# A change to a kernel

A Trainium2 kernel in raw Bass for eight cores. Each change is traced through the code before it is run; then its result is given, and at the end why.

## The inputs

From the reference program:

~~~python
D_MODEL = 1024
BATCH = 1
SEQ = 512
DEPTH = 1
MEM_LEN = 256
HEAD_DIM = 64
N_FOX_HEADS = (D_MODEL // 2) // HEAD_DIM
N_MOBA_HEADS = (D_MODEL // 2) // HEAD_DIM
FOX_WIDTH = N_FOX_HEADS * HEAD_DIM
MOBA_WIDTH = N_MOBA_HEADS * HEAD_DIM
MIX_WIDTH = FOX_WIDTH + MOBA_WIDTH
IN_COLS = 3 * FOX_WIDTH + N_FOX_HEADS + 3 * MOBA_WIDTH
FOX_Q_BLOCK = 128
MOBA_BLOCK = 256
MOBA_TOP_K = 3
MOBA_Q_BLOCK = 32
N_CROSS_HEADS = 4
CROSS_HEAD_DIM = D_MODEL // N_CROSS_HEADS
D_FF = 128 * (-(-(8 * D_MODEL // 3) // 128))
CONV_WIDTH = 3
EPS = 1e-6
kernel_name = "hymba_fox_moba_convffn_layer"
_drawn_inputs = setup_inputs
def setup_inputs(seed: int = 0) -> dict:
    key = jax.random.key(seed)
    ks = jax.random.split(key, 24)
    f32 = jnp.float32
    nrm = lambda k, shape, s: jax.random.normal(k, shape, f32) * s
    gain = lambda k, shape: 1.0 + 0.02 * jax.random.normal(k, shape, f32)
    L = DEPTH
    return {
        "x": jax.random.normal(ks[0], (BATCH, SEQ, D_MODEL), f32),
        "mem": jax.random.normal(ks[1], (BATCH, MEM_LEN, D_MODEL), f32),
        "g_mix": gain(ks[2], (L, D_MODEL)),
        "w_in": nrm(ks[3], (L, D_MODEL, IN_COLS), D_MODEL ** -0.5),
        "b_forget": 3.0 + 0.5 * jax.random.normal(ks[4], (L, N_FOX_HEADS), f32),
        "g_fox": gain(ks[5], (L, FOX_WIDTH)),
        "g_moba": gain(ks[6], (L, MOBA_WIDTH)),
        "w_out": nrm(ks[7], (L, MIX_WIDTH, D_MODEL), MIX_WIDTH ** -0.5),
        "g_cross": gain(ks[8], (L, D_MODEL)),
        "g_mem": gain(ks[9], (L, D_MODEL)),
        "w_q_mem": nrm(ks[10], (L, D_MODEL, D_MODEL), D_MODEL ** -0.5),
        "w_kv_mem": nrm(ks[11], (L, D_MODEL, 2 * D_MODEL), D_MODEL ** -0.5),
        "w_o_mem": nrm(ks[12], (L, D_MODEL, D_MODEL), D_MODEL ** -0.5),
        "g_ffn": gain(ks[13], (L, D_MODEL)),
        "w_up": nrm(ks[14], (L, D_MODEL, 2 * D_FF), D_MODEL ** -0.5),
        "conv_w": nrm(ks[15], (L, CONV_WIDTH, D_FF), CONV_WIDTH ** -0.5),
        "conv_b": nrm(ks[16], (L, D_FF), 0.02),
        "w_down": nrm(ks[17], (L, D_FF, D_MODEL), D_FF ** -0.5),
        "g_final": gain(ks[18], (D_MODEL,)),
    }
def setup_inputs(seed=0):
    import zlib
    import numpy as np
    out = dict(_drawn_inputs(seed))
    spreads = {}
    factors = {'g_fox': 5.136,
     'g_moba': 5.024,
     'g_cross': 8.0,
     'g_mem': 8.0,
     'g_ffn': 4.792,
     'conv_b': 7.341,
     'g_final': 2.907}
    for name, (base, spread) in spreads.items():
        noise = np.random.default_rng([zlib.crc32(name.encode()), seed]).standard_normal(out[name].shape)
        drawn = base * np.exp(spread * noise) if base else spread * noise
        out[name] = __import__('jax').numpy.asarray(drawn.astype(out[name].dtype))
    for name, factor in factors.items():
        out[name] = (out[name] * factor).astype(out[name].dtype)
    return out
~~~

## The kernel

This version passes the check below. Parts that the changes do not touch are left out, as marked.

~~~python
from contextlib import ExitStack, contextmanager
import numpy as np
import concourse.bass as bass
from concourse import mybir
F32 = mybir.dt.float32
F32R = mybir.dt.float32r
I32 = mybir.dt.int32
ALU = mybir.AluOpType
ACT = mybir.ActivationFunctionType
AX_X = mybir.AxisListType.X
P = 128
NCORES = 8
EPS = 1e-6
BIG = 1.0e30
FLT_MAX = 3.0e38
SEQ, D, MEM = 512, 1024, 256
HD = 64
NH = 8
GW = NH * HD
FF = 2816
TAPS = 3
NX, XD = 4, 256
OWN = SEQ // NCORES
CARRY = TAPS - 1
TOK = OWN + CARRY
KT, NT, MT, FT = D // P, SEQ // P, MEM // P, FF // P
NPAIR = GW // P
CH = 1024
NBLK = 6
LAST_F = FF - 512 * (NBLK - 1)
W_IN = 12
MEMK0 = 2 * W_IN
MEMV0 = MEMK0 + KT
WO0 = MEMV0 + 2
MEMV1 = WO0 + 8
WQ0 = MEMV1 + 2
MEMV2 = WQ0 + 8
XO0 = MEMV2 + 4
UP0 = XO0 + 8
DN0 = UP0 + 8 * (NBLK - 1) + 4
NW = DN0 + FT
KQ_ORDER = [[("K", 0), ("K", 1), ("K", 2)] + [("Q", j) for j in range(KT // 2)] + [("K", 3)],
            [("K", p) for p in range(NPAIR)] + [("Q", j) for j in range(KT // 2)]]
def kq_chunk(kind, g, i):
    return W_IN * g + KQ_ORDER[g].index((kind, i))
XO_ORDER = [(j, half) for j in range(NX - 2) for half in range(2)] + \
           [(j, half) for half in range(2) for j in (NX - 2, NX - 1)]
DN_J = FT // 2
DN_ORDER = [(j, half) for j in range(DN_J - 2) for half in range(2)] + \
           [(j, half) for half in range(2) for j in (DN_J - 2, DN_J - 1)]
DN_END = [(DN_J - 1, half) for half in range(2)]
def memv_chunk(c):
    return (MEMV0, MEMV1, MEMV2, MEMV2 + 2)[c]
CUT_CHUNKS = sorted({kq_chunk("K", g, p) for g in range(2) for p in range(NPAIR)} |
                    {W_IN * g + 8 + i for g in range(2) for i in range(4)} | set(range(MEMK0, MEMV0)) |
                    {memv_chunk(c) + i for c in range(4) for i in range(2)} |
                    {UP0 + 8 * b + kk for b in range(NBLK) for kk in range(4)})
DIRECT = set(range(NW)) - set(CUT_CHUNKS)
USE_ORDER = list(range(MEMV0)) + list(range(WO0, WO0 + 8)) + [MEMV0, MEMV0 + 1] + list(range(WQ0, WQ0 + 8)) + \
            [MEMV1, MEMV1 + 1] + list(range(MEMV2, MEMV2 + 2)) + list(range(XO0, XO0 + 4)) + \
            [MEMV2 + 2, MEMV2 + 3] + list(range(XO0 + 4, NW))
USED = [USE_ORDER.index(c) + 1 for c in range(NW)]
def ring_order():
    k3 = kq_chunk("K", 0, 3)
    order = [("xT", 0), ("w", 0)] + [("xT", i) for i in range(1, 4)] + \
            [("w", 1), ("xs", 0), ("xs", 1), ("w", 2), ("xs", 2), ("xs", 3), ("w", 3), ("w", 4), ("w", k3)]
    for c in [c for c in range(5, NW) if c != k3]:
        order += {W_IN + 2: [("ms", 0)], W_IN + 3: [("ms", 1)], W_IN + 4: [("mT", 0)], W_IN + 5: [("mT", 1)]}.get(c, [])
        order.append(("w", c))
    return order
RING = ring_order()
NRING = len(RING)
RPOS = {e: r for r, e in enumerate(RING)}
CUT = [e[0] in ("xT", "mT") or e[0] == "w" and e[1] not in DIRECT for e in RING]
HALVED = (("xT", 0), ("w", 0), ("xT", 1))
def pieces(e):
    return 2 if e[0] == "xT" or e == ("w", 0) else 1
SPLITS = [sum(cut * pieces(e) for e, cut in zip(RING[:r + 1], CUT)) for r in range(NRING)]
SPLITS[0] = SPLITS[1] = SPLITS[2]
ROUNDS = SPLITS
X_PIECE = [1, 3, 4, 5] + [SPLITS[RPOS[("xT", k // 2)]] - 1 + k % 2 for k in range(4, KT)]
W0_PIECE = [2, 6]
SQUARED = [sum(e[0] in ("xs", "ms") for e in RING[:r + 1]) for r in range(NRING)]
RAW = 8
HL = 4
OPENING = {("w", MEMV0 + 1): ("X", 2), ("w", WO0 + 1): ("T", 2), ("w", WO0 + 3): ("K", 4), ("w", WQ0 + 2): ("H", 8),
           ("w", MEMV2 + 2): ("V", 2), ("w", XO0 + 4): ("S", 1), ("w", UP0 + 4): ("G", 2), ("w", UP0 + 8): ("F", 2),
           ("w", UP0 + 16): ("M", 4)}
SLOT_KIND = ["R"] * RAW + [kind for kind, n in OPENING.values() for _ in range(n)]
SLOTS = len(SLOT_KIND)
FIRST_OF = {kind: e for e, (kind, _) in OPENING.items()}
def free_after(e):
    if e[0] != "w":
        return -1
    return USED[e[1]] + 0.5 if e[1] in DIRECT else USED[e[1]] - 3
def ring_slots():
    slots, uses, before = [], [], []
    free, last = {s: s - 2 * RAW for s in range(RAW)}, {}
    n = RAW
    for r, e in enumerate(RING):
        for s in range(n, n + OPENING.get(e, ("", 0))[1]):
            free[s], n = -1, s + 1
        s = min(free, key=lambda s: (free[s], s)) if r >= RPOS[("w", W_IN)] else r % RAW
        before.append(last.get(s))
        last[s] = r
        slots.append(s)
        uses.append(slots.count(s))
        free[s] = free_after(e)
        if SLOT_KIND[s] == "T":
            del free[s]
    return slots, uses, before
SLOT, USE, BEFORE = ring_slots()
def cut_slots():
    slots, last = {}, {}
    for i, c in enumerate(CUT_CHUNKS):
        slots[c] = i % HL
        last[c] = CUT_CHUNKS[i - HL] if i >= HL else None
    return slots, last
CUT_SLOT, CUT_BEFORE = cut_slots()
UNITS = []
for _g in range(2):
    UNITS += [("K", _g, p) for p in range(NPAIR)] + [("V", _g, 0, 0)]
    UNITS += [("V", _g, 0, i) for i in range(1, NT)] + [("V", _g, 1, i) for i in range(NT)]
UNITS += [("MK", m) for m in range(KT)]
UNITS += [("MV", c, i) for c in range(4) for i in range(MT)]
UPOS = {u: n for n, u in enumerate(UNITS)}
HI_UNITS = [sum(u[0] in ("K", "MK") for u in UNITS[:n + 1]) for n in range(len(UNITS))]
K_UNITS = [sum(u[0] in ("K", "MK") for u in UNITS[:n + 1]) for n in range(len(UNITS))]
def next_cut(c):
    return next((n for n in CUT_BEFORE if CUT_BEFORE[n] == c), None)
def last_chunk(u):
    if u[0] == "K":
        return kq_chunk(*u)
    if u[0] == "V" and u[3] == NT - 1:
        return W_IN * u[1] + 8 + 2 * u[2] + 1
    if u[0] == "MK":
        return MEMK0 + u[1]
    if u[0] == "MV" and u[2] == MT - 1:
        return memv_chunk(u[1]) + 1
    return None
PLAIN = [sum(last_chunk(u) is None for u in UNITS[:n + 1]) for n in range(len(UNITS))]
def first_steps():
    pe, ew, late = [], [], []
    seen = RPOS[("w", 2)]
    def cut_chunk(c):
        nonlocal seen
        for r in range(seen + 1, RPOS[("w", c)] + 1):
            if RING[r][0] != "w":
                ew.append(RING[r])
            elif RING[r][1] not in DIRECT:
                ew.append(("W", RING[r][1]))
        seen = max(seen, RPOS[("w", c)])
    def cut_after(c):
        n = next_cut(c)
        if n is not None and n < MEMV1:
            cut_chunk(n)
    def unit(u, chunks=()):
        pe.append(u)
        ew.append(u)
        for c in chunks:
            cut_after(c)
        if u[0] in ("K", "MK"):
            ew.append((u[0] + "L",) + u[1:])
        ew.extend(late)
        late.clear()
    def attend(*steps):
        for s in steps:
            pe.append(s)
            ew.append(s)
            if s[0] == "S":
                ew.append(("N", s[1]))
            if s[0] == "Y":
                late.append(("YS", s[1]))
    def group(g, tail):
        c0 = W_IN * g
        S, T, Y = (lambda t: ("S", 5 * g + t)), (lambda t: ("T", 5 * g + t)), (lambda p: ("Y", NPAIR * g + p))
        if g == 0:
            pe.extend([("K", 0, 1), ("K", 0, 2), ("RX",)] + [("Q", 0, j) for j in range(KT // 2)])
            ew.extend([("RX",), ("K", 0, 0), ("K", 0, 1), ("KL", 0, 0), ("KL", 0, 1)])
            cut_chunk(kq_chunk("K", 0, 3))
            ew.append(("K", 0, 2))
            cut_chunk(W_IN - 4)
            ew.append(("KL", 0, 2))
            cut_chunk(W_IN - 3)
            ew.extend([("C0",), ("QS", 0), ("C1",)])
            unit(("K", 0, 3))
        else:
            for p in range(NPAIR):
                if p >= 2:
                    cut_after(c0 + p)
                unit(("K", g, p))
                if p < len(tail):
                    attend(*tail[p])
                cut_after(c0 + p)
                if p == 2:
                    ew.append(("MN",))
            ew.append(("MS",))
            pe.extend([("Q", g, j) for j in range(KT // 2)])
            cut_after(c0 + 4)
            ew.append(("QS", g))
        ew.append(("QT", g))
        if g:
            cut_after(c0 + 5)
        unit(("V", g, 0, 0))
        if g == 0:
            ew.extend([("C2",), ("C3",)])
        steps = [[S(0)], [S(1)], [T(0), S(2)], [T(1)], [Y(0), S(3)], [T(2)], [T(3), S(4)], [Y(1), T(4)], [Y(2)], [Y(3)]]
        if g == 0:
            steps.insert(0, [])
        for n in range(2 * NT - 1):
            c, i = divmod(n + 1, NT)
            unit(("V", g, c, i), (c0 + 8 + 2 * c, c0 + 9 + 2 * c) if i == NT - 1 else ())
            if (g, n) == (1, 1):
                pe.append(("RM",))
                ew.append(("RM",))
            attend(*steps.pop(0))
            if (g, n) == (0, 0):
                cut_chunk(W_IN - 2)
                cut_chunk(W_IN - 1)
        return steps
    tail = group(1, group(0, []))
    tail = [[tail[0][0]], [tail[0][1]], tail[1], [], tail[2]]
    for m in range(KT):
        unit(("MK", m))
        if m < len(tail):
            attend(*tail[m])
        cut_after(MEMK0 + m)
        if m == KT - 1:
            pe.append(("YN",))
            ew.append(("YN",))
    return pe, ew
def hymba_layer(nc, stream, own, own_t, small, const, g_final, out):
    with ExitStack() as ctx:
        def sb(name, shape, dt=F32):
            return ctx.enter_context(nc.sbuf_tensor(name, shape, dt))
        def sem(name):
            return ctx.enter_context(nc.semaphore(name))
        bank = [ctx.enter_context(nc.psum_tensor(f"bank{b}", [P, 512], F32)) for b in range(8)]
        PJ, SC, PT, YB = bank[0:3], bank[3:5], bank[5:7], bank[7]
        @contextmanager
        def in_turn():
            with ExitStack() as turn_ctx:
                yield lambda name, shape, dt=F32: turn_ctx.enter_context(nc.sbuf_tensor(name, shape, dt))
        raw = sb("raw", [P, 6, CH])
        w_h, w_l = sb("w_h", [P, HL, CH], F32R), sb("w_l", [P, HL, CH], F32R)
        vec = sb("vec", [P, 193])
        cst = sb("cst", [P, 665 + OWN])
        ident = cst[:, 0:P]
        pos, pos_c, keep, ones = cst[:, 128:129], cst[:, 129:130], cst[:, 130:131], cst[:, 136:137]
        h = sb("h", [P, D])
        h_t = sb("h_t", [P, KT, TOK])
        xot = sb("xot", [P, KT, TOK])
        qx_h, qx_l = sb("qx_h", [P, KT, TOK], F32R), sb("qx_l", [P, KT, TOK], F32R)
        y_f = sb("y_f", [P, KT, TOK])
        sq = sb("sq", [P, KT, TOK])
        ones_row = y_f[0:NH, :, :].rearrange("p k t -> p (k t)")[:, 0:SEQ]
        y_sq, y_acc = sq[:, 0, :], sq[:, 1:3, :]
        ones_all = sb("ones_all", [P, P])
        r_q = sb("r_q", [P, TOK])
        nmax = sb("nmax", [P, 4])
        CLOW, CPACK = 32, 48
        ZLOW = 32
        def carried(t, d, hh):
            return t[d, :, 2 * hh:2 * hh + 2]
        def carried_low(t, d, hh):
            return t[d, :, CLOW + 2 * hh:CLOW + 2 * hh + 2]
        def carried_of(t, p):
            return t[:, :, :].rearrange("p a b -> p (a b)")[:, CPACK * p:CPACK * (p + 1)]
        k_s = sb("k_s", [P, 2, SEQ])
        r_spread = k_s[:, 0, :]
        lg = sb("lg", [P, 2, SEQ])
        with ExitStack() as early:
            wf = early.enter_context(nc.sbuf_tensor("wf", [P, KT, ZLOW + NH], F32R))
        pr = sb("pr", [P, 2, SEQ])
        prx = lg[:, :, :].rearrange("p a b -> p (a b)")
        fz = [lg[0:NH, 0, :], lg[0:NH, 1, :], pr[0:NH, 0, :], pr[0:NH, 1, :]]
        minima, sums, inv_s = sb("minima", [P, 16]), sb("sums", [P, 16]), sb("inv_s", [P, 16])
        S_X, S_MEM, S_H1, S_H2, S_FIN = range(5)
        ss, ms, mh, rm = (sb(n, [P, 5, 8]) for n in ("ss", "ms", "mh", "rm"))
        NEWTON = 3
        rs = sb("rs", [P, 5, NEWTON + 1, 8])
        halves = sb("halves", [P, 3])
        r_x, r_g, r_dup = sb("r_x", [P, 1]), sb("r_g", [P, 1]), sb("r_dup", [P, 1])
        with in_turn() as sbt:
            q_f = sbt("q_f", [P, NPAIR, TOK])
            q_h, q_l = sbt("q_h", [P, NPAIR, P], F32R), sbt("q_l", [P, NPAIR, P], F32R)
            qc = sbt("qc", [P, NPAIR, CPACK + 4], F32R)
            c_hl = sbt("c_hl", [P, SEQ], F32R)
            s_low = sbt("s_low", [16, SEQ])
            f_mask, dist = sbt("f_mask", [P, SEQ]), sbt("dist", [P, SEQ])
            fc_mask, mc_bias = sbt("fc_mask", [16, SEQ]), sbt("mc_bias", [16, SEQ])
            m_bias = sbt("m_bias", [P, 2, SEQ])
            pt = sbt("pt", [P, 2, NT, 2 * TOK])
            pc = sbt("pc", [P, NT, 16])
        more_h = sb("more_h", [P, 8, CH])
        with in_turn() as sbt:
            sel = sbt("sel", [P, 528 + CPACK - 16], F32R)
            r_row = sbt("r_row", [P, SEQ + MEM])
        with in_turn() as sbt:
            xp_f = sbt("xp_f", [P, 2 * NX, TOK])
        with in_turn() as sbt:
            gf = sbt("gf", [P, D])[0:OWN, :]
        sb("past_r_row", [P, 1328])
# ... lines 304 to 331 left out
        V_MIX, V_MEM, V_Y, V_CROSS, V_FFN, V_CW, V_CB, V_B, V_WF = 0, 8, 16, 24, 32, 40, 106, 128, 129
        def col(k):
            return vec[:, k:k + 1]
# ... lines 335 to 373 left out
        PE_STEPS, EW_STEPS = first_steps()
        FINAL = (slice(0, 512), slice(512, 768), slice(768, D))
        def flat(t):
            return t[:, :, :].rearrange("p a b -> p (a b)")
        def cut_slot(c):
            return w_h[:, CUT_SLOT[c], :], w_l[:, CUT_SLOT[c], :]
        def w_view(c, kind):
            n = {"F": P, "V": 256, "T": 512}[kind]
            return tuple(w.rearrange("p (k n) -> p k n", n=n) for w in cut_slot(c))
        def unit_done(eng, s):
            c = last_chunk(s)
            if c is None:
                eng.wait_ge(pj_done, PLAIN[UPOS[s]])
            else:
                eng.wait_ge(used, USED[c])
        def chunk_ready(eng, c):
            if c in DIRECT:
                entry_landed(eng, RPOS[("w", c)])
            else:
                eng.wait_ge(split, SPLITS[RPOS[("w", c)]])
        def entry(r):
            s = SLOT[r]
            views = [raw[:, n, :] for n in range(6)] + [more[:, n, :] for n in (6, 7)] + \
                    [more_x[:, n, :] for n in range(2)] + [more_t[:, n, :] for n in range(2)] + \
                    [more[:, n, :] for n in range(4)] + [more_h[:, n, :] for n in range(8)] + \
                    [more[:, n, :] for n in (4, 5)] + [flat(k_s)] + [more_f[:, n, :] for n in (0, 2, 1, 3)] + \
                    [more_m[:, n, :] for n in range(4)]
            return views[s]
        def entry_landed(eng, r):
            eng.wait_ge(landed[SLOT[r]], 16 * USE[r])
        def round_w(act, c):
            r = RPOS[("w", c)]
            entry_landed(act, r)
            if CUT_BEFORE[c] is not None:
                act.wait_ge(used, USED[CUT_BEFORE[c]])
            nc.scalar.activation(cut_slot(c)[0], entry(r), ACT.Copy).then_inc(rounded, 1)
        def cut_w(dve, c):
            r = RPOS[("w", c)]
            dve.wait_ge(rounded, ROUNDS[r])
            o_h, o_l = cut_slot(c)
            nc.vector.tensor_tensor(o_l, entry(r), o_h.bitcast(F32), ALU.subtract).then_inc(split, 1)
        def inv_rms(dve, s, sums_in, rows, n, width, base=None):
            done = 0
            cols = [slice(e, e + 1) for e in range(n)] if n <= 2 else [slice(0, n)]
            def done_step(per_column):
                nonlocal done
                done += per_column * len(cols)
                dve.wait_ge(rms[s], done)
            for e in cols:
                x = sums_in[:, e]
                if base is None:
                    nc.vector.tensor_scalar(ms[0:rows, s, e], x, 1.0 / width, EPS, ALU.mult, ALU.add)\
                      .then_inc(rms[s], 1)
                    nc.vector.tensor_scalar(mh[0:rows, s, e], x, -0.5 / width, -0.5 * EPS, ALU.mult, ALU.add)\
                      .then_inc(rms[s], 1)
                else:
                    nc.vector.scalar_tensor_tensor(out=ms[0:rows, s, e], in0=x, scalar=1.0 / width, in1=base[0],
                                                   op0=ALU.mult, op1=ALU.add).then_inc(rms[s], 1)
                    nc.vector.scalar_tensor_tensor(out=mh[0:rows, s, e], in0=x, scalar=-0.5 / width, in1=base[1],
                                                   op0=ALU.mult, op1=ALU.add).then_inc(rms[s], 1)
            done_step(2)
            for e in cols:
                nc.vector.tensor_scalar(rs[0:rows, s, 0, e].bitcast(I32), ms[0:rows, s, e].bitcast(I32), -0.5,
                                        float(0x5f3759df), ALU.mult, ALU.add).then_inc(rms[s], 1)
            done_step(1)
# ... lines 439 to 454 left out
        RMS_DONE = 3 + 2 * NEWTON
# ... lines 456 to 473 left out
        def over(r, n):
            return r.unsqueeze(1).to_broadcast([P, n, r.shape[-1]])
        def tiles(b, n, w):
            return b[:, 0:n * w].rearrange("p (f t) -> p f t", t=w)
        def half_of(t, half):
            return t[:, 4 * half:4 * half + 4, :]
        def gains(at, half):
            return vec[:, at + 4 * half:at + 4 * half + 4].unsqueeze(2).to_broadcast([P, 4, TOK])
        def rinv(s, e, rows=P):
            return rs[0:rows, s, NEWTON, e:e + 1]
        block = ctx.enter_context(nc.Block())
        @block.sync
        def _(sp):
            sp.dma_start(vec[:, :], small).then_inc(vec_landed, 16)
            for r in range(NRING):
                if BEFORE[r] is not None:
                    if RING[BEFORE[r]][0] in ("xs", "ms"):
                        sp.wait_ge(squared, SQUARED[BEFORE[r]])
                    elif CUT[BEFORE[r]]:
                        sp.wait_ge(split, SPLITS[BEFORE[r]])
                    else:
                        sp.wait_ge(used, USED[RING[BEFORE[r]][1]])
                if RING[r] == FIRST_OF["X"]:
                    sp.wait_ge(used, MEMK0)
# ... lines 498 to 507 left out
                if RING[r] == FIRST_OF["M"]:
                    sp.wait_ge(used, USED[MEMV2 + 3])
                if RING[r] == FIRST_OF["G"]:
                    sp.wait_ge(xs_done, 1)
# ... lines 512 to 518 left out
                else:
                    sp.dma_start(entry(r), stream[r]).then_inc(landed[SLOT[r]], 16)
                if RING[r] == ("xs", 2):
                    sp.dma_start(h[0:TOK, :], own).then_inc(own_landed, 16)
                if RING[r] == ("xs", 3):
                    sp.dma_start(h_t[:, :, :], own_t).then_inc(ownt_landed, 16)
                    sp.dma_start(cst[:, :], const).then_inc(const_landed, 16)
# ... lines 526 to 552 left out
            def slope_bias(p):
                if p >= 2:
                    pool.wait_ge(lg_done, 5 + p)
                nc.gpsimd.tensor_scalar(m_bias[:, p % 2, :], dist[:, :], cst[:, 131 + p:132 + p], None, ALU.mult)\
                  .then_inc(mb_ready, 1)
            slope_bias(0)
            slope_bias(1)
            def put_carried(g, p):
                n = NPAIR * g + p
                pool.wait_ge(pt_put, 5 * g + 1)
                if n >= 2:
                    pool.wait_ge(y_done, n - 1)
                for hh in range(2):
                    nc.gpsimd.tensor_copy(pt[:, n % 2, :, TOK * hh + OWN:TOK * (hh + 1)],
                                          pc[:, :, 4 * p + 2 * hh:4 * p + 2 * hh + 2]).then_inc(pc_put, 1)
            def square_y(n):
                g, p = divmod(n, NPAIR)
                pool.wait_ge(y_out, n + 1)
                if p >= 2:
                    pool.wait_ge(y_summed, (NPAIR - 1) * g + p - 1)
                nc.gpsimd.tensor_tensor(y_acc[:, g, :] if p == 0 else y_sq, y_f[:, n, :], y_f[:, n, :],
                                        ALU.mult).then_inc(y_squared, 1)
                if p == 0:
                    return
                pool.wait_ge(y_squared, n + 1)
                nc.gpsimd.tensor_tensor(y_acc[:, g, :], y_acc[:, g, :], y_sq, ALU.add).then_inc(y_summed, 1)
# ... lines 579 to 595 left out
        def _(act):
# ... lines 597 to 600 left out
            def round_xt(i):
                r = RPOS[("xT", i)]
                for j in range(2):
                    k = 2 * i + j
                    if j == 0 and RING[r] in HALVED:
                        act.wait_ge(half_landed[r], 16)
                    else:
                        entry_landed(act, r)
                    nc.scalar.activation(x_h[:, k, :], entry(r)[:, j * SEQ:(j + 1) * SEQ], ACT.Copy,
                                         scale=col(V_MIX + k)).then_inc(rounded, 1)
                    if k in (0, 3):
                        round_w0(k // 3)
            def round_w0(n):
                if n:
                    entry_landed(act, 1)
                else:
                    act.wait_ge(half_landed[1], 16)
                part_ = slice(512 * n, 512 * (n + 1))
                nc.scalar.activation(cut_slot(0)[0][:, part_], entry(1)[:, part_], ACT.Copy).then_inc(rounded, 1)
            def square_rows(name, i):
                r = RPOS[(name, i)]
                entry_landed(act, r)
                s = S_X if name == "xs" else S_MEM
                if (name, i) == ("xs", 0):
                    act.wait_ge(cleared, 1)
                nc.scalar.activation(entry(r), entry(r), ACT.Square, accum_out=ss[:, s, i:i + 1]).then_inc(squared, 1)
            def round_mt(i):
                r = RPOS[("mT", i)]
                entry_landed(act, r)
                for j in range(4):
                    k = 4 * i + j
                    ins = nc.scalar.activation(m_h[:, k, :], entry(r)[:, j * MEM:(j + 1) * MEM], ACT.Copy,
                                               scale=col(V_MEM + k))
                ins.then_inc(rounded, 1)
            def exp_row(t):
                rows = 16 if t % 5 == 0 else P
                if rows == 16:
                    act.wait_ge(s_done, t + 1)
                    if t:
                        act.wait_ge(lg_done, 1)
                    nc.scalar.activation(s_low[:, :], SC[t % 2][CLOW:CLOW + 16, :], ACT.Copy).then_inc(s_low_put, 1)
                act.wait_ge(lg_done, t + 1)
                if t >= 2:
                    act.wait_ge(pt_turned, t - 1)
                nc.scalar.activation(pr[0:rows, t % 2, :], lg[0:rows, t % 2, :], ACT.Exp, scale=-1.0,
                                     bias=minima[0:rows, t:t + 1], accum_out=sums[0:rows, t:t + 1]).then_inc(p_exp, 1)
            for i in range(4):
                round_xt(i)
            round_w(act, 1)
            square_rows("xs", 0)
            square_rows("xs", 1)
            round_w(act, 2)
            square_rows("xs", 2)
            act.wait_ge(own_landed, 16)
            nc.scalar.activation(junk[0:TOK, :], h[0:TOK, :], ACT.Square, accum_out=ss[0:TOK, S_X, NT:NT + 1])\
              .then_inc(own_squared, 1)
            square_rows("xs", 3)
            act.wait_ge(z_done, 1)
            nc.scalar.activation(fz[1], YB[ZLOW:ZLOW + NH, :], ACT.Copy).then_inc(z_low, 1)
# ... lines 660 to 662 left out
            for s in EW_STEPS:
                kind = s[0]
                if kind == "W":
                    round_w(act, s[1])
                elif kind == "mT":
                    round_mt(s[1])
                elif kind == "ms":
                    square_rows("ms", s[1])
                elif kind == "RX":
                    act.wait_ge(r_turned, 1)
# ... lines 673 to 732 left out
            def square_half(half, ready, n, signal):
                act.wait_ge(ready, n)
                nc.scalar.activation(half_of(sq, half), half_of(h_t, half), ACT.Square).then_inc(signal, 1)
            def mv_put(c, i):
                unit_done(act, ("MV", c, i))
                if (c, i) == (0, 0):
                    act.wait_ge(used, USED[WO0 + 3])
                nc.scalar.activation(vm_f[:, i, 256 * c:256 * (c + 1)], PJ[UPOS[("MV", c, i)] % 3][:, 0:256], ACT.Copy,
                                     scale=rinv(S_MEM, i)).then_inc(vm_put, 1)
            def round_qx(half):
                act.wait_ge(used, USED[WQ0 + 4 * half + 3])
                nc.scalar.activation(half_of(qx_h, half), tiles((SC[1], PT[0])[half], 4, TOK), ACT.Copy).then_inc(qx_hi, 1)
            def xexp(hp):
                act.wait_ge(nmax_ready, hp + 1)
                for j in (2 * hp, 2 * hp + 1):
                    nc.scalar.activation(prx[0:TOK, j * MEM:(j + 1) * MEM], SC[hp][0:TOK, (j % 2) * MEM:(j % 2 + 1) * MEM],
                                         ACT.Exp, scale=r_x[0:TOK, :], bias=nmax[0:TOK, j:j + 1],
                                         accum_out=sums[0:TOK, 10 + j:11 + j]).then_inc(xp_exp, 1)
            def put_xp(hp):
                act.wait_ge(xp_turned, hp + 1)
                nc.scalar.activation(half_of(xp_f, hp), tiles((PT[1], YB)[hp], 4, TOK), ACT.Copy).then_inc(xp_put, 1)
# ... lines 754 to 790 left out
            def g_scale(b):
                act.wait_ge(used, USED[UP0 + 8 * b + 3])
                act.wait_ge(rg_ready, 1)
                if b >= 2:
                    act.wait_ge(g_turned, b - 1)
                w = 512 if b < NBLK - 1 else LAST_F
                nc.scalar.activation(g_tok[0:TOK, b % 2, 0:w], (SC[1], PT[0])[b % 2][0:TOK, 0:w], ACT.Copy,
                                     scale=r_g[0:TOK, :]).then_inc(g_scaled, 1)
            def u_scale(b):
                act.wait_ge(used, USED[UP0 + 8 * b + 7])
                act.wait_ge(rdup_ready, 2)
                if b >= 2:
                    act.wait_ge(u_turned, b - 1)
                nc.scalar.activation(u_tok[:, b % 2, 0:256], (PT[1], YB)[b % 2][:, 0:256], ACT.Copy, scale=r_dup[:, :])\
                  .then_inc(u_scaled, 1)
            def nf(b):
                return 4 if b < NBLK - 1 else LAST_F // P
            def keep_gates(b):
                n = nf(b)
                act.wait_ge(g_turned, b + 1)
                if b >= 2:
                    act.wait_ge(g_conv, b - 1)
                src = tiles(PJ[(0, 2)[b % 2]], n, TOK)
                nc.scalar.activation(g_t[:, b % 2, 0:n, CARRY:TOK], src[:, :, 0:OWN], ACT.Copy).then_inc(g_kept, 1)
                nc.scalar.activation(g_t[:, b % 2, 0:n, 0:CARRY], src[:, :, OWN:TOK], ACT.Copy).then_inc(g_kept, 1)
            def newest_tap(b):
                act.wait_ge(g_kept, 2 * (b + 1))
                if b >= 2:
                    act.wait_ge(hid_ready, b - 1)
                for f in range(nf(b)):
                    ins = nc.scalar.activation(g_c[:, b % 2, f, :], g_t[:, b % 2, f, CARRY:TOK], ACT.Identity,
                                               scale=col(V_CW + 2 * FT + 4 * b + f), bias=col(V_CB + 4 * b + f))
                ins.then_inc(g_tap2, 1)
            def silu(b):
                act.wait_ge(g_conv, b + 1)
                n = nf(b)
                nc.scalar.activation(g_c[:, b % 2, 0:n, :], g_c[:, b % 2, 0:n, :], ACT.Silu).then_inc(g_silu, 1)
# ... lines 828 to 856 left out
        def _(dve):
# ... lines 858 to 861 left out
            def cut_xt(i):
                r = RPOS[("xT", i)]
                for j in range(2):
                    k = 2 * i + j
                    dve.wait_ge(rounded, X_PIECE[k])
                    nc.vector.scalar_tensor_tensor(
                        out=x_l[:, k, :], in0=entry(r)[:, j * SEQ:(j + 1) * SEQ], scalar=col(V_MIX + k),
                        in1=x_h[:, k, :].bitcast(F32), op0=ALU.mult, op1=ALU.subtract).then_inc(split, 1)
                    if k in (0, 3):
                        cut_w0(k // 3)
            def cut_w0(n):
                dve.wait_ge(rounded, W0_PIECE[n])
                part_ = slice(512 * n, 512 * (n + 1))
                o_h, o_l = cut_slot(0)
                nc.vector.tensor_tensor(o_l[:, part_], entry(1)[:, part_], o_h[:, part_].bitcast(F32), ALU.subtract)\
                  .then_inc(split, 1)
            def cut_mt(i):
                r = RPOS[("mT", i)]
                dve.wait_ge(rounded, ROUNDS[r])
                for j in range(4):
                    k = 4 * i + j
                    ins = nc.vector.scalar_tensor_tensor(
                        out=m_l[:, k, :], in0=entry(r)[:, j * MEM:(j + 1) * MEM], scalar=col(V_MEM + k),
                        in1=m_h[:, k, :].bitcast(F32), op0=ALU.mult, op1=ALU.subtract)
                ins.then_inc(split, 1)
            def spread(s, n):
                nc.vector.tensor_copy(r_spread[:, 0:n * P].rearrange("p (i j) -> p i j", i=n),
                                      rs[:, s, NEWTON, 0:n].unsqueeze(2).to_broadcast([P, n, P]))\
                  .then_inc(r_spread_ready, 1)
            def k_cut(s, o_h, o_l, w):
                u = UPOS[s]
                dve.wait_ge(pj_hi, HI_UNITS[u])
                nc.vector.tensor_tensor(o_l, k_s[:, (K_UNITS[u] - 1) % 2, 0:w], o_h.bitcast(F32), ALU.subtract)\
                  .then_inc(pj_free, 1)
            def k_scale(s, w, at):
                u = UPOS[s]
                n = K_UNITS[u] - 1
                unit_done(dve, s)
                dve.wait_ge(r_row_ready, 2 if at else 1)
                if n >= 2:
                    prev = [v for v in UNITS if v[0] in ("K", "MK")][n - 2]
                    dve.wait_ge(pj_free, UPOS[prev] + 1)
                nc.vector.tensor_tensor(k_s[:, n % 2, 0:w], PJ[u % 3][:, 0:w], r_row[:, at:at + w], ALU.mult)\
                  .then_inc(k_scaled, 1)
            def v_cut(s, o_h, o_l, scale):
                u = UPOS[s]
                dve.wait_ge(pj_hi, HI_UNITS[u])
                nc.vector.scalar_tensor_tensor(out=o_l, in0=PJ[u % 3][:, 0:256], scalar=scale, in1=o_h.bitcast(F32),
                                               op0=ALU.mult, op1=ALU.subtract).then_inc(pj_free, 1)
            def logits(t):
# ... lines 912 to 927 left out
                nc.vector.tensor_tensor_reduce(lg[0:rows, t % 2, :], SC[t % 2][0:rows, :], add, 1.0, FLT_MAX,
                                               ALU.add, ALU.min, minima[0:rows, t:t + 1]).then_inc(lg_done, 1)
            nc.vector.memset(ss[:, S_X, :], 1.0).then_inc(cleared, 1)
            nc.vector.memset(ones_row, 1.0)
# ... lines 932 to 944 left out
            for s in EW_STEPS:
# ... lines 946 to 951 left out
                elif kind == "MS":
                    dve.wait_ge(pj_free, UPOS[("K", 1, NPAIR - 1)] + 1)
                    spread(S_MEM, MT)
                elif kind == "mT":
                    cut_mt(s[1])
                elif kind == "C0":
# ... lines 958 to 963 left out
                    dve.wait_ge(f_dve, 2)
                    nc.vector.tensor_scalar(fz[2], fz[3], vec[0:NH, V_B:V_B + 1], 0.0, ALU.add, ALU.min)\
                      .then_inc(f_dve, 1)
                elif kind == "C2":
# ... lines 968 to 984 left out
                elif kind == "QS":
                    g = s[1]
                    dve.wait_ge(used, USED[kq_chunk("Q", g, KT // 2 - 1)])
                    dve.wait_ge(rq_ready, 1)
                    if g == 1:
# ... lines 990 to 1027 left out
            def h1_part(g, half):
                n = 2 * g + half
                dve.wait_ge(used, USED[WO0 + 2 * n + 1])
                t, o = half_of(h_t, half), tiles(tmp[:, half, :], 4, TOK)
                if g == 1:
                    dve.wait_ge(h1_add, half + 1)
                nc.vector.tensor_tensor(o, tiles((SC, PT)[g][half], 4, TOK), over(r_y[:, g * TOK:(g + 1) * TOK], 4), ALU.mult)\
                  .then_inc(h1_scaled, 1)
                dve.wait_ge(h1_scaled, n + 1)
                nc.vector.tensor_tensor(t, t, o, ALU.add).then_inc(h1_add, 1)
            def with_gain(half, ready, n, gain, signal):
                dve.wait_ge(ready, n)
                nc.vector.tensor_tensor(half_of(a_f, half), half_of(h_t, half), gains(gain, half), ALU.mult)\
                  .then_inc(signal, 1)
            def low_qx(half):
                dve.wait_ge(qx_hi, half + 1)
                nc.vector.tensor_tensor(half_of(qx_l, half), tiles((SC[1], PT[0])[half], 4, TOK),
                                        half_of(qx_h, half).bitcast(F32), ALU.subtract).then_inc(qx_lo, 1)
            def xmax(hp):
                dve.wait_ge(xs_done, hp + 1)
                m = minima[0:TOK, 10 + 2 * hp:12 + 2 * hp]
                nc.vector.tensor_reduce(m, SC[hp][0:TOK, :].rearrange("p (a b) -> p a b", a=2), AX_X, ALU.max)\
                  .then_inc(xmax_ready, 1)
                dve.wait_ge(xmax_ready, hp + 1)
                dve.wait_ge(rx_ready, 1)
                nc.vector.tensor_scalar(nmax[0:TOK, 2 * hp:2 * hp + 2], m, r_x[0:TOK, :], -1.0, ALU.mult, ALU.mult)\
                  .then_inc(nmax_ready, 1)
            def norm_xp(hp):
                dve.wait_ge(xp_exp, 2 * hp + 2)
                nc.vector.reciprocal(inv_s[0:TOK, 10 + 2 * hp:12 + 2 * hp], sums[0:TOK, 10 + 2 * hp:12 + 2 * hp])\
                  .then_inc(xinv, 1)
                dve.wait_ge(xinv, hp + 1)
                for j in (2 * hp, 2 * hp + 1):
                    p = prx[0:TOK, j * MEM:(j + 1) * MEM]
                    ins = nc.vector.tensor_scalar(p, p, inv_s[0:TOK, 10 + j:11 + j], None, ALU.mult)
                ins.then_inc(xp_norm, 1)
            def put_ox(hp):
                dve.wait_ge(xv_done, hp + 1)
                nc.vector.tensor_copy(half_of(ox_f, hp), tiles((PT[0], SC[0])[hp], 4, TOK)).then_inc(ox_put, 1)
# ... lines 1067 to 1093 left out
            def h2_part(half):
                dve.wait_ge(used, USED[XO0 + (5, 7)[half]])
                t = half_of(h_t, half)
                nc.vector.tensor_tensor(t, tiles((PT[1], YB)[half], 4, TOK), t, ALU.add).then_inc(h2_add, 1)
# ... lines 1098 to 1106 left out
            def nf(b):
                return 4 if b < NBLK - 1 else LAST_F // P
            def last_u():
                b = NBLK - 1
                dve.wait_ge(u_turned, b - 1)
                dve.wait_ge(g_scaled, b + 1)
                nc.vector.tensor_scalar(u_tok[0:OWN, b % 2, 0:LAST_F], (SC[1], PT[0])[b % 2][0:OWN, LAST_F:2 * LAST_F],
                                        rinv(S_H2, 0, OWN), None, ALU.mult).then_inc(u_scaled, 1)
            def older_taps(b):
                dve.wait_ge(g_tap2, b + 1)
                for tap, signal in ((1, g_tap1), (0, g_conv)):
                    for f in range(nf(b)):
                        o = g_c[:, b % 2, f, :]
                        ins = nc.vector.scalar_tensor_tensor(out=o, in0=g_t[:, b % 2, f, tap:tap + OWN],
                                                             scalar=col(V_CW + tap * FT + 4 * b + f), in1=o,
                                                             op0=ALU.mult, op1=ALU.add)
                    ins.then_inc(signal, 1)
                    if tap:
                        dve.wait_ge(signal, b + 1)
# ... lines 1126 to 1150 left out
            def h_half(half):
                return h[0:OWN, half * 512:(half + 1) * 512]
            def add_packed(half):
                t = h_half(half)
                dve.wait_ge(used, NW - 3 + 2 * half)
                nc.vector.tensor_copy(t[:, 0:256], (SC[1], PT[1])[half][0:OWN, 0:256]).then_inc(o_mid, 1)
            def add_end(n):
                f = FINAL[n]
                dve.wait_ge(o_mid, 1 if n == 0 else 2)
                dve.wait_ge(o_part, 1 if n == 0 else 2)
                t, o = h[0:OWN, f], (YB, PT[0], PJ[1])[n][0:OWN, f.start % 512:(f.stop - 1) % 512 + 1]
                nc.vector.tensor_tensor(t, o, t, ALU.add).then_inc(o_add, 1)
            def gain(n):
                f = slice(256 * n, 256 * (n + 1))
                nc.vector.tensor_tensor(final[:, f], h[0:OWN, f], gf[:, f], ALU.mult).then_inc(gained, 1)
            def column(t, e):
                return t[0:OWN, S_FIN, e:e + 1]
# ... lines 1168 to 1179 left out
            for n in range(2):
                dve.wait_ge(sq3, n + 1)
                for t, w in ((ms, 1.0), (mh, -0.5)):
                    if n == 0:
                        nc.vector.tensor_scalar(column(t, 1), halves[0:OWN, 0:1], w / D, w * EPS, ALU.mult, ALU.add)\
# ... lines 1185 to 1190 left out
            dve.wait_ge(sq3, 3)
            inv_rms(dve, S_FIN, halves[0:OWN, 2:3], OWN, 1, D, (column(ms, 2), column(mh, 2)))
            nc.vector.scalar_tensor_tensor(out=h[0:OWN, 512:D], in0=h[0:OWN, 512:D], scalar=rinv(S_FIN, 0, OWN),
                                           in1=gf[:, 512:D], op0=ALU.mult, op1=ALU.mult).then_inc(final_dve, 1)
        @block.tensor
        def _(pe):
            def mm3(o, sh, sl, mh, ml, start, stop):
                nc.tensor.matmul(o, sl, mh, start=start, stop=False)
                nc.tensor.matmul(o, sh, ml, start=False, stop=False)
                return nc.tensor.matmul(o, sh, mh, start=False, stop=stop)
            def k_tile(c, o, a_h, a_l):
                chunk_ready(pe, c)
                wh, wl = w_view(c, "F")
                for k in range(KT):
                    last = mm3(o, wh[:, k, :], wl[:, k, :], a_h[:, k, :], a_l[:, k, :], k == 0, k == KT - 1)
                last.then_inc(used, 1)
                return last
            def v_tile(c, o, a_h, a_l, t, signal_used):
                for k in range(KT):
                    if k % 4 == 0:
                        chunk_ready(pe, c + k // 4)
                    wh, wl = w_view(c + k // 4, "V")
                    last = mm3(o, a_h[:, k, t], a_l[:, k, t], wh[:, k % 4, :], wl[:, k % 4, :], k == 0, k == KT - 1)
                    if signal_used and k == 3:
                        last.then_inc(used, 1)
                if signal_used:
                    last.then_inc(used, 1)
                return last
            def two_tiles(o, w, a, start, stop):
                for n in range(2):
                    f = slice(n * HD, (n + 1) * HD)
                    ins = nc.tensor.matmul(o[f, :], w[:, f], a, start=start, stop=stop)
                return ins
            def feature_rows(c, o, a, k0, first, last_k, w=TOK):
                chunk_ready(pe, c)
                wt = entry(RPOS[("w", c)]).rearrange("p (k n) -> p k n", n=512)
                for j in range(2):
                    k = k0 + j
                    for f in range(4):
                        ins = two_tiles(o[:, f * w:(f + 1) * w], wt[:, j, f * P:(f + 1) * P], a[:, k, 0:w],
                                        k == first and f == 0, k == last_k and f == 3)
                ins.then_inc(used, 1)
            def turn(o, src, rows):
                return nc.tensor.transpose(o, src, ident[0:rows, 0:rows])
            def turn_r(n, signal):
                pe.wait_ge(r_spread_ready, signal)
                for i in range(n):
                    last = turn(PT[0][:, i * P:(i + 1) * P], r_spread[:, i * P:(i + 1) * P], P)
                if n == NT:
                    last = turn(PT[1][:, 0:TOK], k_s[0:TOK, 1, 0:P], TOK)
                last.then_inc(r_turned, 1)
            def bank_free(u):
                if u >= 3:
                    if UNITS[u - 3][0] in ("K", "MK"):
                        pe.wait_ge(k_scaled, K_UNITS[u - 3])
                    elif UNITS[u - 3][0] == "MV":
                        pe.wait_ge(vm_put, u - 3 - UPOS[("MV", 0, 0)] + 1)
                    else:
                        pe.wait_ge(pj_free, u - 2)
# ... lines 1250 to 1285 left out
            def values(n):
                g, p = divmod(n, NPAIR)
                pe.wait_ge(pt_put, 5 * g + p + 2)
                pe.wait_ge(pc_put, 2 * (n + 1))
                pe.wait_ge(pj_free, UPOS[("V", g, p // 2, NT - 1)] + 1)
                pe.wait_ge(y_out, n)
                for k in range(NT):
                    for hh in range(2):
                        last = nc.tensor.matmul(YB[hh * HD:(hh + 1) * HD, 0:TOK], v_f[:, k, p * P + hh * HD:p * P + (hh + 1) * HD],
                                                pt[:, n % 2, k, hh * TOK:(hh + 1) * TOK], start=k == 0, stop=k == NT - 1)
                last.then_inc(y_done, 1)
            def unit(s):
# ... lines 1298 to 1302 left out
                elif s[0] == "MK":
                    pe.wait_ge(split, SPLITS[RPOS[("mT", 1)]])
                    last = k_tile(MEMK0 + s[1], o[:, 0:MEM], m_h, m_l)
                elif s[0] == "V":
                    _, g, c, i = s
                    last = v_tile(W_IN * g + 8 + 2 * c, o[:, 0:256], x_h, x_l, slice(i * P, (i + 1) * P), i == NT - 1)
                elif s[0] == "MV":
                    _, c, i = s
# ... lines 1311 to 1367 left out
            def wq(half, kk):
                pe.wait_ge(a1_full, kk // 2 + 1)
                feature_rows(WQ0 + 4 * half + kk, (SC[1], PT[0])[half], a_f, 2 * kk, 0, KT - 1)
            def xscores(hp):
                pe.wait_ge(qx_lo, hp + 1)
                for j in (2 * hp, 2 * hp + 1):
                    o = SC[hp][0:TOK, (j % 2) * MEM:(j % 2 + 1) * MEM]
                    for k in (2 * j, 2 * j + 1):
                        last = mm3(o, qx_h[:, k, :], qx_l[:, k, :], km_h[:, k, :], km_l[:, k, :], k == 2 * j, k == 2 * j + 1)
                last.then_inc(xs_done, 1)
            def turn_xp(hp):
                pe.wait_ge(xp_norm, hp + 1)
                for e in range(4):
                    last = turn((PT[1], YB)[hp][:, e * TOK:(e + 1) * TOK],
                                prx[0:TOK, hp * 512 + e * P:hp * 512 + (e + 1) * P], TOK)
                last.then_inc(xp_turned, 1)
            def xvalues(hp):
                pe.wait_ge(xp_put, hp + 1)
                pe.wait_ge(vm_put, 4 * (hp + 1))
                for e in range(4):
                    j = 2 * hp + e // 2
                    f = slice(j * XD + (e % 2) * P, j * XD + (e % 2 + 1) * P)
                    for t in range(MT):
                        last = two_tiles((PT[0], SC[0])[hp][:, e * TOK:(e + 1) * TOK], vm_f[:, t, f],
                                         xp_f[:, 2 * j + t, :], t == 0, t == MT - 1)
                last.then_inc(xv_done, 1)
            def wom(i):
                j, half = XO_ORDER[i]
                pe.wait_ge(ox_put, j // 2 + 1)
                feature_rows(XO0 + i, (PT[1], YB)[half], ox_f, 2 * j, 0, KT - 1)
# ... lines 1398 to 1424 left out
            def own_rows(o, c, own, k0, last_k, first=None):
                chunk_ready(pe, c)
                w = entry(RPOS[("w", c)]).rearrange("p (k n) -> p k n", n=512)
                for j in range(2):
                    k = k0 + j
                    for a in range(2):
                        ins = nc.tensor.matmul(o[a * OWN:(a + 1) * OWN, 0:256], own(k), w[:, j, a * 256:(a + 1) * 256],
                                               start=k == first, stop=k == last_k)
                ins.then_inc(used, 1)
# ... lines 1434 to 1447 left out
            def ups(b):
                c0 = UP0 + 8 * b + 4
                if b >= 2:
                    pe.wait_ge(u_scaled, b - 1)
                for kk in range(4):
                    own_rows((PT[1], YB)[b % 2], c0 + kk, lambda k: a_f[:, k, 0:OWN], 2 * kk, KT - 1, 0)
            def nf(b):
                return 4 if b < NBLK - 1 else LAST_F // P
            def turn_g(b):
                pe.wait_ge(g_scaled, b + 1)
                if b >= 2:
                    pe.wait_ge(g_kept, 2 * (b - 1))
                for f in range(nf(b)):
                    last = turn(PJ[(0, 2)[b % 2]][:, f * TOK:(f + 1) * TOK], g_tok[0:TOK, b % 2, f * P:(f + 1) * P], TOK)
                last.then_inc(g_turned, 1)
            def turn_u(b):
                pe.wait_ge(u_scaled, b + 1)
                if b >= 2:
                    pe.wait_ge(hid_ready, b - 1)
                o = (PJ[1], SC[0])[b % 2]
                for f in range(2):
                    if b < NBLK - 1:
                        last = turn(o[:, f * P:(f + 1) * P], u_tok[:, b % 2, f * P:(f + 1) * P], P)
                    else:
                        last = turn(o[:, f * OWN:(f + 1) * OWN], u_tok[0:OWN, b % 2, f * P:(f + 1) * P], OWN)
                last.then_inc(u_turned, 1)
# ... lines 1474 to 1485 left out
            def residual(half):
                pe.wait_ge((g_scaled, u_scaled)[half], NBLK - 1)
                for kk in (0, 2, 1, 3):
                    a = kk // 2
                    nc.tensor.matmul((SC[1], PT[1])[half][a * OWN:(a + 1) * OWN, (kk % 2) * P:(kk % 2 + 1) * P],
                                     h_t[:, 4 * half + kk, 0:OWN], ident, start=kk % 2 == 0, stop=False)
            residual(0)
            residual(1)
            def down(c):
# ... lines 1495 to 1497 left out
                if (j, half) not in DN_END:
                    own_rows((SC[1], PT[1])[half], DN0 + c, lambda k: hid_f[:, k, :], k0, FT - 3)
                    return
                chunk_ready(pe, DN0 + c)
                w = entry(RPOS[("w", DN0 + c)]).rearrange("p (k n) -> p k n", n=512)
                for n, f in enumerate((slice(0, 256), slice(256, 512)) if half else (slice(0, 512),)):
                    o = (YB, PT[0], PJ[1])[half + n]
# ... lines 1505 to 1517 left out
def _tiles(w, rows, cols):
    a, b = rows
    return w[a * P:b * P, cols[0]:cols[1]].reshape(b - a, P, cols[1] - cols[0]).transpose(1, 0, 2).reshape(P, CH)
# ... lines 1521 to 1528 left out
    def mem_values(c):
        return [_tiles(w_kv, (4 * j, 4 * j + 4), (D + 256 * c, D + 256 * (c + 1))) for j in range(2)]
# ... lines 1531 to 1545 left out
def _constants(core):
# ... lines 1547 to 1564 left out
    c[:, 665:665 + OWN] = np.tile(np.eye(OWN, dtype=np.float32), (2, 1))
    return c
def kernel(x, mem, g_mix, w_in, b_forget, g_fox, g_moba, w_out, g_cross, g_mem, w_q_mem, w_kv_mem, w_o_mem,
# ... lines 1568 to 1570 left out
    x0, m0 = np.asarray(x)[0], np.asarray(mem)[0]
    first = lambda a: np.asarray(a)[0]
    chunks = _weights(first(w_in), first(w_kv_mem), first(w_out), first(w_q_mem), first(w_o_mem), first(w_up),
                      first(w_down))
    xt, mt = x0.T, m0.T
    entry = {"w": lambda i: chunks[i], "xs": lambda i: x0[i * P:(i + 1) * P], "ms": lambda i: m0[i * P:(i + 1) * P],
             "xT": lambda i: _tiles(xt, (2 * i, 2 * i + 2), (0, SEQ)),
             "mT": lambda i: _tiles(mt, (4 * i, 4 * i + 4), (0, MEM))}
    stream = np.ascontiguousarray(np.stack([entry[kind](i) for kind, i in RING]))
    columns = [np.asarray(a).reshape(-1, P) for a in (g_mix, g_mem, g_fox, g_moba, g_cross, g_ffn, conv_w, conv_b)]
# ... lines 1581 to 1589 left out
        before = x0[t0 - CARRY:t0] if core else x0[0:CARRY]
# ... lines 1591 to 1595 left out
    args = [nc.dram_tensor(n, a.shape, F32, kind="ExternalInput").ap() for n, a in in_maps[0].items()]
    out = nc.dram_tensor("out", (OWN, D), F32, kind="ExternalOutput").ap()
# ... lines 1598 to 1601 left out
~~~

## The check

Each version is built for the chip and then run in the instruction-level simulator with its race detector on. The run must end, and the outputs must be finite and agree with the reference within bounds. A version can fail by a data race, a semaphore race, a deadlock, NaN or inf, wrong values, a read of memory that it has not written, or a refusal by the build. The simulator fills memory that was never written with NaN and refuses most reads of bytes that still belong to an earlier tile.

## Change 1, to the kernel above

~~~diff
--- before.py
+++ after.py
@@ -90,8 +90,10 @@
 SLOTS = len(SLOT_KIND)
 FIRST_OF = {kind: e for e, (kind, _) in OPENING.items()}
 def free_after(e):
+    if e[0] in ("xT", "xs"):
+        return -1
     if e[0] != "w":
-        return -1
+        return W_IN if e[0] == "ms" else USED[W_IN + 8] - 2.5
     return USED[e[1]] + 0.5 if e[1] in DIRECT else USED[e[1]] - 3
 def ring_slots():
     slots, uses, before = [], [], []
~~~

### Trace

1. One hunk, in `free_after`. `xT` and `xs` still give -1. `ms` now gives `W_IN` = 12 instead of -1, and `mT` now gives `USED[W_IN + 8] - 2.5` instead of -1. The keys feed `ring_slots`, hence `SLOT`, `USE`, `BEFORE`: which slot each entry lands in, which `landed[...]` semaphore counts it, and which wait the sync queue takes. No shape, bank or instruction is added.

2. The constants. `USE_ORDER` begins with `range(MEMV0)`, so `USED[c]` = c+1 for c < 32, and `mT` gives 21 - 2.5 = 18.5. Cut chunks below 24 are 0, 1, 2, 7, 8-15 and 20-23; 3-6 and 16-19 are direct. A cut chunk's key is USED-3 and a direct chunk's is USED+0.5.

3. State at `("w", 12)`, which is r = 20 (`RING` puts w7 before w5). Until then slots follow `r % RAW`: slot 0 w8 (6), 1 w9 (7), 2 w10 (8), 3 w11 (9), 4 w4 (5.5), 5 w7 (5), 6 w5 (6.5), 7 w6 (7.5).

4. Run by hand after the change: w12 slot 5 (key 10), w13 slot 4 (11), ms0 slot 0 (12), w14 slot 6 (12), ms1 slot 1 (12), w15 slot 7 (13), mT0 slot 2 (18.5), w16 slot 3 (17.5), mT1 slot 5 (18.5), w17 slot 4 (18.5). Then w18 takes slot 0 after ms0, w19 slot 1 after ms1, w20 slot 6 after w14, w21 slot 7 after w15. For w22 the keys are 19.5, 20.5, 18.5, 17.5, 18.5, 18.5, 18 and 19. The least is slot 3, so `BEFORE` of w22 is w16.

5. For comparison, the old keys: w14 reuses ms0's slot, w15 ms1's, w16 mT0's, w17 mT1's; w18 and w19 take slots 2 and 3; w20, w21, w22, w23 follow w12, w13, w14, w15. There w22 waited only for the split of w14.

6. Is any overwrite left unordered? The sync loop derives its wait from `BEFORE`: `squared` for `ms`, `split` for cut entries, `used` for direct ones. `if RING[BEFORE[r]][0] in ("xs", "ms")` covers w18 and w19, and `wait_ge(split, SPLITS[BEFORE[r]])` covers the successors of mT0 and mT1. `landed` uses the recomputed `SLOT` and `USE`. No race follows from the new placement.

7. Can w22's new wait be met? w16 is direct, so sync runs `sp.wait_ge(used, USED[RING[BEFORE[r]][1]])`, i.e. `used` ≥ 17. That count needs the first Q chunk of group 1 consumed on the tensor queue.

8. Who needs w22 first? In `group(1, tail)`, p = 2 runs `if p >= 2: cut_after(c0 + p)` before `unit(("K", g, p))`. `CUT_BEFORE[22]` is 14 (four places earlier in `CUT_CHUNKS`), so `cut_after(14)` puts ("W", 22) into `ew` ahead of ("K",1,2). `round_w` then runs `entry_landed(act, r)`, and `cut_w` on the vector queue waits `rounded`. Its other wait, `used` ≥ 15, is met by K(1,2) on the tensor queue and is harmless.

9. What does the tensor queue need to reach Q(1,0)? Group 0's leftover steps are [T3,S4], [Y1,T4], [Y2], [Y3], so its order is K(1,2), Y2, K(1,3), Y3, then the Q steps. `values(3)` has `pe.wait_ge(y_out, n)` with n = 3, so Y2 must already have left `YB`.

10. The incrementing line of `y_out` is left out. Pool only waits on it in `square_y`, and the Trainium skill's PSUM page says GpSimd and DMA cannot touch PSUM, so the move out of `YB` falls to the scalar or vector engine. The steps for Y2, ("Y",2) and its late ("YS",2), both stand after ("W",22) in `ew`; both engines walk that list in order.

11. The loop closes: w22's DMA waits for `used` 17; that waits for Q(1,0); Q(1,0) stands behind Y3; Y3 waits for Y2's evacuation; that stands behind ("W",22), which waits for w22's landing. Could the tensor queue pass earlier? Even K(1,3) brings `used` only to 16.

12. Remaining places: w23 goes to slot 6 after w20's split, whose step ("W",20) precedes it; w24 and w26 follow mT0 and mT1, split before w20. At ("w", 33) no slot below 8 holds -1, so slots 8 and 9 still open first. None of these adds a fault.

13. Forecast: the cycle in step 11 comes from fixed slot assignment and holds on every schedule, with no earlier race found. The kernel should stop with sync waiting for `used` 17 before w22, scalar and vector stuck at chunk 22.

Verdict before the run: it deadlocks (chance of passing: 4 in 100).

### Result

The version deadlocked.

~~~text
DeadlockException: Deadlock detected!
simulate(): machine quiescent with 38 timeline(s) still parked — deadlock:
  Core 0: ACT waits for SP, SP waits for PE, PE waits for DVE, DVE waits for ACT.
  Core 0: ACT is stuck at I-568 (EventSemaphore, just before kernel.py:411): landed3 (Sem103) is 64 and must be >= 80. SP I-120 (DMACopy, kernel.py:522) would add 16, but SP is stuck at it; 4 more instructions would add to it.
  Core 0: SP is stuck at I-1
~~~

## Trying a fix

Steps 4 and 7 to 11 found this fault. `landed3` at 64 against 80 is the missing fifth landing in slot 3: chunk 22 after `w16`. SP's wait on PE is `used` 17, and PE, DVE and ACT close step 11's loop. The message is cut at SP's own line. The `mT` key must sort below the 17.5 of `w16`.

~~~diff
--- before.py
+++ after.py
@@ -94,5 +94,5 @@
         return -1
     if e[0] != "w":
-        return W_IN if e[0] == "ms" else USED[W_IN + 8] - 2.5
+        return W_IN if e[0] == "ms" else USED[W_IN + 4] - 0.5
     return USED[e[1]] + 0.5 if e[1] in DIRECT else USED[e[1]] - 3
 def ring_slots():
~~~

With key 16.5 the placements up to `w21` stay, and `w22` and `w23` follow `mT0` and `mT1`, whose splits precede ("W", 20). The remaining keys are then those of the kernel before the change, so from `w24` on each entry follows the same predecessor; `w24` takes the wait for `used` 17, after all K chunks have landed. Only slot numbers below 8 are permuted. The risk is a left-out line that relies on a particular slot; that seems small. Chance of passing: 90 in 100.

The patched version passed the check.

The run confirms that the circle at `w22` is gone; the patched version was not run on a chip. The patch cures the fault: `w22` and `w23` now wait for the splits of `mT0` and `mT1`, and no wait is added or removed by hand. It gives up the key 18.5 for `mT`; the key 12 for `ms` stays. The printed lines show no other place to mend. That no left-out line relies on a slot number below 8 was assumed; the pass supports it.

## Why change 1 failed

The deciding rule is that no wait may depend on work queued behind its own waiter; it comes from the code and the message. `free_after` only guesses when a slot frees, and the order that binds is the wait on `BEFORE`. Before the change, w16's slot passed to w24, whose step in `ew` stands behind `("QS", 1)`, which itself waits for the last Q chunk of group 1. The waits are the program's own, so a chip would hang too (not run).

The trace in hindsight. The forecast was right, and steps 4 and 7 to 11 decided it. Step 5's old order (w22 after w14) also recounts. Step 10 inferred the incrementer of `y_out` from left-out lines; the message's PE waiting for DVE fits the vector engine without naming the semaphore. The pass of the patched version, whose one edit is the `mT` key, bears out that w22's place behind w16 was the fault.

To carry over. When a change alters the keys that choose a ring slot, recompute each entry's predecessor, and check that the count its DMA then waits for can be reached without any work queued behind the first in-order step that needs that entry.
